# A change to a kernel

A Trainium2 kernel in raw Bass. Each change is traced through the code before it is run; then its result is given, and at the end why.

## The inputs

From the reference program:

~~~python
D_MODEL = 1024
BATCH = 1
SEQ = 512
DEPTH = 2
DEC_BATCH = 8
DEC_SEQ = 16
PAST_LEN = 256
CHUNK = 64
Q_BLOCK = 128
N_A = DEPTH // 2
N_B = DEPTH - N_A
SB_HEADS = 16
SB_HEAD_DIM = D_MODEL // SB_HEADS
SB_WIDTH = SB_HEADS * SB_HEAD_DIM
DA_HEADS = 8
DA_HEAD_DIM = D_MODEL // (2 * DA_HEADS)
DA_V_DIM = 2 * DA_HEAD_DIM
DA_WIDTH = DA_HEADS * DA_V_DIM
DA_QK_WIDTH = DA_HEADS * 2 * DA_HEAD_DIM
ROT_DIM = DA_HEAD_DIM // 4
ROPE_THETA = 500000.0
NORM_EPS = 1e-6
MASK_VALUE = -1e30
kernel_name = "yoco_stickbreak_diffattn_stream_step"
_drawn_inputs = setup_inputs
def setup_inputs(seed: int = 0) -> dict:
    key = jax.random.key(seed)
    ks = jax.random.split(key, 32)
    f32 = jnp.float32
    D = D_MODEL
    sd = D ** -0.5
    def nrm(k, shape, s=1.0):
        return jax.random.normal(k, shape, f32) * s
    def gain(k, shape):
        return 1.0 + 0.05 * jax.random.normal(k, shape, f32)
    return {
        "x_prompt": nrm(ks[0], (BATCH, SEQ, D)),
        "x_sample": nrm(ks[1], (DEC_BATCH, DEC_SEQ, D)),
        "c_prompt": nrm(ks[2], (BATCH, D)),
        "c_sample": nrm(ks[3], (DEC_BATCH, D)),
        "cache_a_k": nrm(ks[4], (N_A, DEC_BATCH, PAST_LEN, SB_HEADS, SB_HEAD_DIM)),
        "cache_a_v": nrm(ks[5], (N_A, DEC_BATCH, PAST_LEN, SB_HEADS, SB_HEAD_DIM)),
        "cache_b_k": nrm(ks[6], (DEC_BATCH, PAST_LEN, DA_HEADS, 2, DA_HEAD_DIM)),
        "cache_b_v": nrm(ks[7], (DEC_BATCH, PAST_LEN, DA_HEADS, DA_V_DIM)),
        "ln_pre_a": gain(ks[8], (N_A, D)),
        "ln_post_a": gain(ks[9], (N_A, D)),
        "mod_w_a": nrm(ks[10], (N_A, D, 3 * D), sd),
        "mod_b_a": nrm(ks[11], (N_A, 3 * D), 0.02),
        "w_in_a": nrm(ks[12], (N_A, D, 4 * SB_WIDTH), sd),
        "w_out_a": nrm(ks[13], (N_A, SB_WIDTH, D), SB_WIDTH ** -0.5),
        "ln_kv": gain(ks[14], (D,)),
        "mod_w_kv": nrm(ks[15], (D, 2 * D), sd),
        "mod_b_kv": nrm(ks[16], (2 * D,), 0.02),
        "w_kv_b": nrm(ks[17], (D, DA_QK_WIDTH + DA_WIDTH), sd),
        "ln_pre_b": gain(ks[18], (N_B, D)),
        "ln_post_b": gain(ks[19], (N_B, D)),
        "mod_w_b": nrm(ks[20], (N_B, D, 3 * D), sd),
        "mod_b_b": nrm(ks[21], (N_B, 3 * D), 0.02),
        "w_in_b": nrm(ks[22], (N_B, D, DA_QK_WIDTH + DA_WIDTH), sd),
        "w_out_b": nrm(ks[23], (N_B, DA_WIDTH, D), DA_WIDTH ** -0.5),
        "lambda_q1": nrm(ks[24], (N_B, DA_HEAD_DIM), 0.1),
        "lambda_k1": nrm(ks[25], (N_B, DA_HEAD_DIM), 0.1),
        "lambda_q2": nrm(ks[26], (N_B, DA_HEAD_DIM), 0.1),
        "lambda_k2": nrm(ks[27], (N_B, DA_HEAD_DIM), 0.1),
        "subln_b": gain(ks[28], (N_B, DA_V_DIM)),
    }
def setup_inputs(seed=0):
    import zlib
    import numpy as np
    out = dict(_drawn_inputs(seed))
    spreads = {}
    factors = {'mod_b_kv': 2.701, 'lambda_q1': 5.746, 'lambda_k1': 8.0}
    for name, (base, spread) in spreads.items():
        noise = np.random.default_rng([zlib.crc32(name.encode()), seed]).standard_normal(out[name].shape)
        drawn = base * np.exp(spread * noise) if base else spread * noise
        out[name] = __import__('jax').numpy.asarray(drawn.astype(out[name].dtype))
    for name, factor in factors.items():
        out[name] = (out[name] * factor).astype(out[name].dtype)
    return out
~~~

## The kernel

This version passes the check below. Parts that the changes do not touch are left out, as marked.

~~~python
import math
from contextlib import ExitStack
import numpy as np
import concourse.bass as bass
from concourse import mybir
from concourse.alu_op_type import AluOpType as ALU
F32 = mybir.dt.float32
BF16 = mybir.dt.bfloat16
F32R = mybir.dt.float32r
ACT = mybir.ActivationFunctionType
AX = mybir.AxisListType
P = 128
D = 1024
KT = D // P
SEQ = 512
NT = SEQ // P
NSEQ = 8
NEW = 16
TT = NT + 1
TOK = TT * P
PAST = 256
PK = PAST // P
KEYS = PAST + NEW
PAIRS = 8
HD = 64
CHUNK = 64
NC = 512
ROWS = 1 + NSEQ
# ... lines 29 to 31 left out
ROT = HD // 4
HALF = ROT // 2
LAMBDA_INIT = 0.8 - 0.6 * math.exp(-0.3)
HEAD = 8
UNITS = [(h, i) for i in (3, 2, 1, 0) for h in (0, 1)]
KB = 256
C_ID, C_SEL, C_EXP, C_EXS, C_COS, C_SIN, C_M0, C_M1 = 0, 128, 137, 265, 393, 433, 473, 474
# ... lines 39 to 46 stand in the diff
        t[p % 32 == r, C_SEL + r] = 1.0
        t[(p % 32 == r) & (p < HD), C_SE2 + r] = 1.0
        t[(p % 32 == r) & (p >= HD), C_SE2 + ROWS + r] = 1.0
# ... lines 50 to 52 left out
    inv = np.float32(500000.0) ** (-np.arange(0, ROT, 2, dtype=np.float32) / np.float32(ROT))
    for i in range(TT):
        pos = (P * i + p) if i < NT else PAST + p % NEW
# ... lines 56 to 61 stand in the diff
    for g in range(2):
        t[p, C_PAIR + P * g + NEW * (4 * g + p // 32) + p % NEW] = 1.0
    return t
def mask_table():
    q, k = np.arange(P)[:, None], np.arange(P)[None, :]
    return np.concatenate([
        np.where(k < q, 0.0, NEG), np.where(k // HD <= q // HD, 0.0, NEG),
        np.where(np.arange(NEW)[None, :] < q % NEW, 0.0, NEG), np.eye(P)], axis=1).astype(np.float32)
def build(nc, i, o):
    ctx = ExitStack()
    with ctx:
        def sb(name, shape, dt=F32):
            return ctx.enter_context(nc.sbuf_tensor(name, shape, dt))
        def sem(name):
            return ctx.enter_context(nc.semaphore(name))
# ... lines 77 to 84 left out
        X, RA, RB, RC, RD, KN = (region(20) for _ in range(6))
        X_r, RA_r = (rounded[:, 20 * KB * n:20 * KB * (n + 1)] for n in range(2))
        WR, RH = region(16), region(5)
# ... lines 88 to 91 left out
        def sub(r, a, n):
            return r[:, int(a * KB):int(a * KB) + n]
# ... lines 94 to 107 left out
        mask_sb, mask_da = maskb[:, 0:P], maskb[:, P:2 * P]
        mask_new, identb = maskb[:, 2 * P:2 * P + NEW], maskb[:, 2 * P + NEW:]
# ... lines 110 to 113 left out
        small = sb("small", [P, 64])
# ... lines 115 to 122 left out
        NF = len(PIECES)
        X_ORDER = [NT] + list(range(NT))
        first = [cut(r, a, k=KT, n=2 * P * (k1 - k0)) for (r, a), (k0, k1) in
# ... lines 126 to 133 left out
        kT, qT, v, knat, qnat = feat(RA), feat(RB), tok(RC), tok(RD), tok(KN)
        gT = [feat(RD), feat(RC)]
        xh2, hkv32, hb32 = tok(RC), feat(RD), feat(RB)
        kbT, qbT, vb, kbn, qbn, obuf = feat(RA), feat(RB), tok(RD), tok(KN), tok(X), tok(X)
# ... lines 138 to 141 left out
        pr, wT = cut(KN, 0, b=2, c=2, n=NC), cut(KN, 8, b=2, n=NC)
# ... lines 143 to 155 left out
        vnewb = [qbT[:, 2 * b:2 * b + 2, 0:SEQ] for b in range(2)]
        ktcb = [cut(KN, 8.5 * b, k=PAIRS, n=KEYS) for b in range(2)]
        qbb = cut(KN, 17, k=PAIRS, n=32)
        WTW = P + NEW
# ... lines 160 to 166 stand in the diff
            "av": i["cache_a_v"].rearrange("a s (k p) (c h) d -> (a s) p k c (h d)", p=P, c=2),
            "bk": i["cache_b_k"].rearrange("s (k p) (a h) c d -> s p k a (h c d)", p=P, a=2),
# ... lines 169 to 191 left out
        chunks = [("aq", wa, 0), ("aq", wa, 1), ("ak", wa, 2), ("ak", wa, 3), ("av", wa, 4), ("av", wa, 5),
                  ("ya", woa, 0), ("ya", woa, 1),
                  ("bk", wkv, 0), ("bk", wkv, 1), ("bv", wkv, 2), ("bv", wkv, 3), ("bq", wb, 0), ("bq", wb, 1),
                  ("yb", wob, 0), ("yb", wob, 1)]
        SL = 4
# ... lines 197 to 204 stand in the diff
            return [NT] + list(range(NT)) if ci in (YA, YA + 1) else list(range(TT))
        def weight_slot(n):
# ... lines 207 to 209 left out
        for ci, (kind, _, _) in enumerate(chunks):
# ... lines 211 to 237 left out
        for ci in range(YA):
# ... lines 239 to 253 left out
        s_const, s_mask, s_c, s_vec, s_lam_in = (sem(n) for n in ("const_in", "mask_in", "c_in", "vectors_in", "lambda_in"))
        s_x = [sem(f"x_in{t}") for t in range(TT)]
        s_spread = sem("spread_rounded")
        s_maskb, s_silu_c, s_cz, s_lam, s_lamx = (sem(n) for n in (
            "masks_cast", "silu_c", "c_zeroed", "lambda_dots", "lambda_exp"))
        s_gb, s_first = sem("gate_vectors_in"), [sem(f"first_in{n}") for n in range(NF)]
        s_w, s_mw = [sem(f"weights_in{b}") for b in range(2)], [sem(f"mod_weights_in{b}") for b in range(2)]
        s_whi_k, s_wlo_k = sem("w_high_one_k"), sem("w_low_one_k")
        s_whi, s_wlo, s_wu = sem("w_high"), sem("w_low"), sem("w_slot_used")
        s_mu, s_macc, s_msum, s_mout, s_mdone = (sem(n) for n in (
            "mod_slot_used", "mod_first_summed", "mod_partial_read", "mod_out", "mod_read"))
        s_dve = sem("dve_chain")
        s_ss, s_sqrt, s_rstd, s_xh0, s_xh = (sem(n) for n in (
            "squares_summed", "sqrt_done", "rstd_ready", "normed_first", "normed_dve"))
        NORM_DVE = [NT] + list(range(NT))
        s_tr, s_trA, s_trV = sem("transposed"), sem("transposed_read_act"), sem("transposed_read_dve")
        s_pj, s_pjA, s_pjV = sem("projected"), sem("projected_read_act"), sem("projected_read_dve")
# ... lines 271 to 276 stand in the diff
        s_gact, s_gate = sem("gate_silu"), sem("gated")
        s_zero = sem("zeroed")
        a_gs, a_gg, s_gs = sem("a_gate_sigmoid"), sem("a_gate_silu"), sem("samples_gated")
        s_gw = [[sem(f"g_weights_in{l}{b}") for b in range(2)] for l in "ab"]
        s_ghi, s_glo, s_g, s_gr = ([sem(f"g_{n}_{l}") for l in "ab"] for n in ("w_high", "w_low", "projected", "read"))
        a_z, a_sig, a_ex, a_mul, a_t, a_at, a_av, a_or = (sem("a_" + n) for n in (
            "z_ready", "sigmoids", "scanned", "a_ready", "t_ready", "at_ready", "o_ready", "o_read"))
        c_kt, c_krA, c_krV, c_q, c_z, c_sig, c_ex, c_mul, c_t, c_at, c_av, c_or, c_ot, c_od = (sem("c_" + n) for n in (
            "k_transposed", "k_read_act", "k_read_dve", "q_staged", "z_ready", "sigmoids", "scanned",
            "a_ready", "t_ready", "at_ready", "o_ready", "o_read", "o_transposed", "o_done"))
        c_k, c_v, c_vn = ([sem(f"c_{n}_in{b}") for b in range(2)] for n in ("k", "v", "vnew"))
        b_s, b_mx, b_nb, b_p, b_rc, b_c1, b_w, b_t, b_wt, b_o, b_or = (sem("b_" + n) for n in (
            "s_ready", "max", "neg_max", "p_ready", "reciprocal", "coefficient", "w_ready", "t_ready",
            "wt_ready", "o_ready", "o_read"))
        (d_kt, d_krA, d_krV, d_q, d_s, d_mx, d_nb, d_p, d_rc, d_rs, d_cm, d_wt, d_wtr, d_o, d_or) = (
            sem("d_" + n) for n in ("k_transposed", "k_read_act", "k_read_dve", "q_staged", "s_ready",
                                    "max", "neg_max", "p_ready", "reciprocal", "row_scale", "combiner", "wt_ready",
                                    "wt_read", "o_ready", "o_read"))
        d_k, d_v, d_vn, d_out = ([sem(f"d_{n}{b}") for b in range(2)] for n in ("k_in", "v_in", "vnew_in", "o_out"))
        s_osq, s_oss, s_ov, s_osr, s_og, s_oin, s_out = (sem(n) for n in (
# ... lines 297 to 308 left out
        def wait_read(eng, ci, t):
            for e, v_ in freed[ci, t]:
                eng.wait_ge({"act": s_pjA, "dve": s_pjV}[e], v_)
        def wait_chunk_read(eng, ci):
            for t in (TT - 2, TT - 1):
                wait_read(eng, ci, t)
        ALL = [("s", 0), ("s", 1)] + [("p", k) for k in range(KT)]
        ENTRY = [("s", 0), ("s", 1), ("h", (0, 0)), ("h", (0, 1)), ("h", (0, 2)), ("h", (1, 0)), ("h", (1, 1)), ("h", (1, 2)),
                 ("h", (0, 3)), ("h", (1, 3))]
# ... lines 318 to 324 stand in the diff
        def piece_of(k):
# ... lines 326 to 332 stand in the diff
            tr_of[st] = []
            for g, grp in enumerate(groups):
                engines = ["dve"] if st == "og" or grp[0] == "q" else ["act"] if st in ("xa", "xb") else [("act", "dve")[g % 2]]
                tr_of[st].append((len(uses), grp))
                uses.append((engines, banks[g % len(banks)]))
# ... lines 338 to 342 left out
        def wait_group_read(eng, st, grp):
            wait_tr_read(eng, next(n for n, g in tr_of[st] if g == grp))
# ... lines 345 to 349 left out
        def tr_dst(dst, grp):
            kind, k = grp
# ... lines 352 to 362 left out
        beside = {}
        start_steps = {(1, 1): [("first", 2)], (1, 3): [("second", 2)], (1, 4): [("turn", 4), ("turn", 5)],
                       (2, 1): [("turn", 6)], (2, 3): [("first", 3)], (3, 0): [("second", 3)], (3, 1): [("turn", 7)],
                       (3, 2): [("turn", 8)], (4, 0): [("turn", 9), ("first", 4)], (4, 2): [("second", 4)],
                       (4, 3): [("turn", 10)], (5, 0): [("turn", 11)], (5, 3): [("turn", 12)]}
        for k, idx in ((0, 4), (0, 5), (1, 6), (1, 7), (3, 8), (3, 9)):
            beside.setdefault((YB, k), []).append(("og", idx))
        for idx in range(len(ALL)):
            beside.setdefault((A0 + 4, idx + 1) if idx < 7 else (A0 + 5, idx - 6), []).append(("ka", idx))
# ... lines 372 to 379 stand in the diff
        def split_ready(eng, name, k):
# ... lines 381 to 383 left out
            elif name == "ya":
# ... lines 385 to 390 left out
        def h_columns(name):
            return slice(0, SEQ if name in ("ya", "yb") else TOK)
        tr_out = {"ka": kT, "qa": qT, "kb": kbT, "q1b": qbT}
        def beside_slot(n):
            return [g for k in (2 * (n % SL), 2 * (n % SL) + 1) for g in beside.get((n // SL, k), []) if g[0] in tr_out]
        turned = [("k", 0, c) for c in range(4)]
        for s in range(NSEQ):
# ... lines 398 to 403 stand in the diff
        def bank_b(use):
# ... lines 405 to 407 left out
        def _(sp):
            sp.dma_start(cin, i["cT"]).then_inc(s_c, 16)
            sp.dma_start(const[:, 0:C_EXP], i["consts"][:, 0:C_EXP]).then_inc(s_const, 16)
# ... lines 411 to 448 left out
            sp.dma_start(const[:, C_EXP:C_N], i["consts"][:, C_EXP:C_N]).then_inc(s_const, 16)
# ... lines 450 to 466 left out
            def gates(l, slots, between):
                def one(p):
                    sp.dma_start(wraw[p % 2].rearrange("p (k n) -> p k n", k=KT), gcols[l][:, :, P * p:P * (p + 1)])\
# ... lines 470 to 477 stand in the diff
                    between(p)
# ... lines 479 to 518 left out
            for pos, t in enumerate(tiles(YA + 1)):
                if pos == 3:
                    load(SL * B0 + 2)
                    load(SL * B0 + 3)
                sp.wait_ge(s_x2, pos + 1)
# ... lines 524 to 529 stand in the diff
            def load_vb(s, b):
                sp.wait_ge(d_o, s + (HEAD - 1))
                for k in range(PK):
# ... lines 533 to 539 stand in the diff
                    sp.wait_ge(b_s, HEAD + NT * 4)
                    load_vb(0, 0)
            gates(1, SL * YB, early_b)
            sp.wait_ge(s_glo[1], HEAD + PAIRS)
            sp.dma_start(kcb[0], caches["bk"][0]).then_inc(d_k[0], 16)
            sp.wait_ge(b_s, HEAD + NT * PAIRS)
# ... lines 546 to 570 left out
        def _(pool):
            for s in (c_q, d_q):
                pool.sem_inc(s, HEAD)
            zeros = [0]
# ... lines 575 to 619 left out
        def _(act):
# ... lines 621 to 730 left out
            def read_group(stage, idx, dst):
                n, grp = tr_of[stage][idx]
                if "act" in uses[n][0]:
                    act.wait_ge(s_tr, n + 1)
                    nc.scalar.activation(tr_dst(dst, grp), tr_bank(n, grp), ACT.Copy).then_inc(s_trA, 1)
# ... lines 736 to 774 left out
            def read_g(l, p, half):
                act.wait_ge(s_g[l], p * 2 + (HEAD + half + 1))
                nc.scalar.activation(gT[l][:, p, 320 * half:320 * (half + 1)], ps[7][:, 0:320], ACT.Copy).then_inc(s_gr[l], 1)
# ... lines 778 to 827 left out
            def split_samples(src, ready):
                for j in range(2):
                    ready(j)
                    part = (slice(None), slice(4 * j, 4 * j + 4), slice(SEQ, TOK))
# ... lines 832 to 865 left out
            nc.scalar.activation(small[:, 2:4], small[:, 0:2], ACT.Exp).then_inc(s_lamx, 1)
            stream(B0, YB, SL, gates=1)
# ... lines 868 to 877 stand in the diff
                w = P * (NT - u)
# ... lines 879 to 881 left out
            def read_o(p, u):
                act.wait_ge(b_o, p * NT + (HEAD + u + 1))
                nc.scalar.activation(obuf[:, NT - 1 - u, bass.ts(p, P)], ps[6][:, 0:P], ACT.Copy,
                                     scale=small[:, 34 + 4 * u:35 + 4 * u]).then_inc(b_or, 1)
            def pair_b(p, b, more):
                for u in range(NT):
                    if u < NT - 1:
                        exps(p, u + 1)
                    elif more:
                        exps(p + 1, 0)
                    read_wt(p, u)
                    if u:
                        read_o(p, u - 1)
                    if u == 1:
# ... lines 896 to 914 stand in the diff
                    act.wait_ge(d_wt, s + HEAD)
                    nc.scalar.activation(spr[:, g, :], ps[2 + g][:, 0:KEYS], ACT.Exp, bias=small[:, 18 + g:19 + g],
                                         scale=SCALE, accum_out=small[:, 20 + g:21 + g]).then_inc(d_p, 1)
# ... lines 918 to 976 left out
        def _(dve):
            chain = [0]
            def link(ins):
                chain[0] += 1
                ins.then_inc(s_dve, 1)
                dve.wait_ge(s_dve, chain[0])
# ... lines 983 to 1147 left out
            def b_mods(s):
                if s % 2 == 0:
                    samples_mod(hb32, hb32, s // 2, 4).then_inc(s_hb, 1)
                for k in (2 * s, 2 * s + 1):
                    prompt_mod(hb32, hb32, k, slice(0, SEQ), 4).then_inc(s_hb, 1)
            def read(ci):
                kind, c = chunks[ci][0], chunks[ci][2]
# ... lines 1155 to 1163 left out
                for t in range(TT):
                    for e, v_ in freed[ci, t]:
# ... lines 1166 to 1173 stand in the diff
                    dve.wait_ge(s_tr, n + 1)
                    nc.vector.tensor_copy(tr_dst(dst, grp), tr_bank(n, grp)).then_inc(s_trV, 1)
            def g_low(l, p, b):
                dve.wait_ge(s_ghi[l], p + (HEAD + 1))
                nc.vector.tensor_tensor(whl[:, b, 1, :], wraw[b], whl[:, b, 0, :].bitcast(F32), ALU.subtract)\
                    .then_inc(s_glo[l], 1)
            def stream(c0, c1, split=1, ahead=0, gates=None):
                for n in range(SL * c0, SL * c1):
                    ci, s = divmod(n, SL)
                    if SL * c0 + split <= n + 1 < SL * c1 + ahead:
# ... lines 1184 to 1190 stand in the diff
                        g_low(gates, 0, 0)
                    if (n, 0) in task_at:
# ... lines 1193 to 1199 left out
                    if ci == B0 + 1:
                        b_mods(s)
# ... lines 1202 to 1207 stand in the diff
            def x_norm(pos):
                t = X_ORDER[pos]
# ... lines 1210 to 1246 left out
            dve.wait_ge(s_const, 32)
            dve.wait_ge(s_mask, 16)
            nc.vector.tensor_copy(spread, const[:, C_EXP:C_EXP + 2 * P]).then_inc(s_spread, 1)
            nc.vector.tensor_copy(maskb[:, :], maskf).then_inc(s_maskb, 1)
            dve.wait_ge(s_lam_in, 32)
# ... lines 1252 to 1261 stand in the diff
                x1, x2 = h4[:, :, :, 0:HALF], h4[:, :, :, HALF:ROT]
                cs, sn = (const[:, c_ + HALF * t0:c_ + HALF * t1].rearrange("p (t d) -> p t d", t=tt).unsqueeze(2)
                          .to_broadcast([P, tt, c, HALF]) for c_ in (C_COS, C_SIN))
                size = tt * c * HALF
                tm = [tmp[:, size * n_:size * (n_ + 1)].rearrange("p (t k d) -> p t k d", t=tt, k=c) for n_ in range(3)]
                nc.vector.tensor_tensor(tm[0], x1, cs, ALU.mult)
                nc.vector.tensor_tensor(tm[1], x2, sn, ALU.mult)
                link(nc.vector.tensor_tensor(tm[2], x1, sn, ALU.mult))
                link(nc.vector.tensor_tensor(x1, tm[0], tm[1], ALU.subtract))
                link(nc.vector.tensor_tensor(tm[0], x2, cs, ALU.mult))
                nc.vector.tensor_tensor(x2, tm[2], tm[0], ALU.add).then_inc(s_rot, 1)
# ... lines 1273 to 1281 left out
            def mul(p, u):
# ... lines 1283 to 1285 left out
                nc.vector.tensor_tensor(b, b, ex[:, u % 2, 0:w - 1], ALU.mult).then_inc(a_mul, 1)
# ... lines 1287 to 1337 left out
            def sample_low(src, n):
                for j in range(2):
                    dve.wait_ge(s_hhs, 2 * n + j + 1)
                    part = (slice(None), slice(4 * j, 4 * j + 4), slice(SEQ, TOK))
                    nc.vector.tensor_tensor(hlo[part], src[part], hhi[part].bitcast(F32), ALU.subtract).then_inc(s_hls, 1)
            def take_o(s):
                dve.wait_ge(c_ot, s + (HEAD + 1))
                for h in range(2):
                    rows = slice(HD * h, HD * (h + 1))
                    own = bank_a(("o", s, 0))[rows, 0:2 * P].rearrange("p (a n) -> p a n", a=PAIRS)[:, :, NEW * h:NEW * (h + 1)]
                    ins = nc.vector.tensor_copy(qT[rows, :, bass.ds(s * NEW + SEQ, NEW)], own)
# ... lines 1349 to 1369 left out
            dve.wait_ge(a_gg, HEAD + KT)
            for j in range(2):
                part = (slice(None), slice(4 * j, 4 * j + 4), slice(SEQ, TOK))
                nc.vector.tensor_tensor(qT[part], qT[part], gT[0][part], ALU.mult).then_inc(s_gs, 1)
# ... lines 1374 to 1379 left out
            link(nc.vector.tensor_scalar(neglam[:, :], small[:, 10:11], -LAMBDA_INIT, None, ALU.add))
            link(nc.vector.scalar_tensor_tensor(sgn[:, :], const[:, C_M1:C_M1 + 1], neglam[:, 0:1],
                                                const[:, C_M0:C_M0 + 1], ALU.mult, ALU.add))
            stream(B0, YB, SL, gates=1)
            dve.wait_ge(s_stored["bk"], 32)
# ... lines 1385 to 1396 stand in the diff
                l, r, c1 = 32 + 4 * u, 34 + 4 * u, 48 + u
                dve.wait_ge(b_p, p * (2 * NT) + (HEAD + 2 * u + 2))
                dve.wait_ge(b_or, p * NT + (HEAD + u + 1 - NT))
                nc.vector.reciprocal(small[:, r:r + 2], small[:, l:l + 2]).then_inc(b_rc, 1)
                dve.wait_ge(b_rc, p * NT + (HEAD + u + 1))
                nc.vector.scalar_tensor_tensor(small[:, c1:c1 + 1], small[:, l:l + 1], small[:, r + 1:r + 2], neglam[:, :],
                                               ALU.mult, ALU.mult).then_inc(b_c1, 1)
# ... lines 1404 to 1429 stand in the diff
                for g in range(2):
                    dve.wait_ge(d_s, s * 2 + (HEAD + g + 1))
                    nc.vector.tensor_reduce(small[:, 16 + g:17 + g], ps[2 + g][:, 0:KEYS], AX.X, ALU.max).then_inc(d_mx, 1)
                    dve.wait_ge(d_mx, s * 2 + (HEAD + g + 1))
                    nc.vector.tensor_scalar(small[:, 18 + g:19 + g], small[:, 16 + g:17 + g], -SCALE, None, ALU.mult)\
# ... lines 1435 to 1437 left out
                for g in range(2):
                    dve.wait_ge(d_p, s * 2 + (HEAD + g + 1))
                    nc.vector.reciprocal(small[:, 22 + g:23 + g], small[:, 20 + g:21 + g]).then_inc(d_rc, 1)
# ... lines 1441 to 1444 left out
                    nc.vector.tensor_scalar(cmat[:, g, :], const[:, C_PAIR + P * g:C_PAIR + P * (g + 1)],
                                            small[:, 24 + g:25 + g], None, ALU.mult).then_inc(d_cm, 1)
            def head_sums(t):
                dve.wait_ge(s_osq, t + (HEAD + 1))
                out = osum[:, bass.ts(t, PAIRS)]
                nc.vector.tensor_reduce(out, osq.rearrange("p c (h e) -> p c h e", e=P), AX.X, ALU.add).then_inc(s_oss, 1)
            def head_variance(c0, c1):
                dve.wait_ge(s_oss, HEAD + c1)
                c = slice(PAIRS * c0, PAIRS * c1)
                nc.vector.tensor_scalar(osum[:, c], osum[:, c], 1.0 / P, EPS, ALU.mult, ALU.add).then_inc(s_ov, 1)
# ... lines 1455 to 1458 left out
            def head_norm(t, a=0, b=2):
                half = PAIRS // 2
# ... lines 1461 to 1509 left out
        def _(pe):
# ... lines 1511 to 1565 left out
            def turn(stage, idx):
                src = tr_src[stage]
                n, (kind, k) = tr_of[stage][idx]
                same = [m for m in range(n) if uses[m][1] == uses[n][1]]
                if same:
                    wait_tr_read(pe, same[-1])
                if stage == "og":
                    pe.wait_ge(s_og, 2 * (NT if kind == "p" else TT))
                for b in range(PIECES[k][1] - PIECES[k][0] if kind == "q" else 4):
                    if kind == "h":
                        t, f = 2 * k[0] + b % 2, 2 * k[1] + b // 2
                    else:
                        t, f = (b, k) if kind == "p" else (NT, PIECES[k][0] + b if kind == "q" else 4 * k + b)
                    if stage == "xa":
                        if idx == 1 and t == X_ORDER[-1]:
                            keep_warm(ps[0], 7)
                        pe.wait_ge(s_xh0, X_ORDER.index(t) + 1)
                    if stage == "og" and t == NT:
                        f = 2 * (f % 4) + f // 4
                    if stage == "xb":
                        pe.wait_ge(s_xh, NORM_DVE.index(t) + 1)
                    last = tp(ps[uses[n][1]][:, P * b:P * (b + 1)], src[:, t, P * f:P * (f + 1)], ident)
                last.then_inc(s_tr, 1)
# ... lines 1589 to 1591 left out
            def project(ci, name):
# ... lines 1593 to 1614 left out
                for step, (k, t) in enumerate(steps):
# ... lines 1616 to 1643 left out
                        pe.wait_ge(s_hls, (2 if name == "yb" else 0) + k // 4 + 1)
                    if k == 0 and ci:
# ... lines 1646 to 1652 stand in the diff
                        last = parts(ps[t][:, :], (hhi[:, k, tt], hlo[:, k, tt]), w, k == 0, k == KT - 1)
                    if k == KT - 1:
                        last.then_inc(s_pj, 1)
                    if step < ends[k]:
                        continue
                    if kk and s < SL - 1:
                        last.then_inc(s_wu, 1)
                    for m in batches_at.get((n, kk), ()):
                        side_mods(m)
                    if (n, kk) in task_at:
                        if task_at[n, kk] == NF:
                            wait_stage_read(pe, "xa")
                            pe.wait_ge(s_const, 32)
                        second(task_at[n, kk])
            pe.wait_ge(s_silu_c, 1)
            pe.wait_ge(s_const, 16)
# ... lines 1669 to 1679 left out
            def gate(l, p, b, n):
                half, kq = divmod(n, 4)
# ... lines 1682 to 1686 left out
                for k in (2 * kq, 2 * kq + 1):
                    tt = slice(320 * half, 320 * (half + 1))
                    last = parts(ps[7][:, 0:320], (w[0][:, k, :], w[1][:, k, :]), (hhi[:, k, tt], hlo[:, k, tt]),
# ... lines 1690 to 1702 left out
            def turn_a(p, u):
# ... lines 1704 to 1706 left out
                for j in range(q + 1):
                    last = tp(ps[4 + u % 2][:, P * j:P * (j + 1)], beta[:, u % 4, P * j:P * (j + 1)], ident)
# ... lines 1709 to 1759 left out
            def scores_s(s, ktcs, b, q, k_read, staged, ready, free, add_mask):
# ... lines 1761 to 1763 left out
                for g in range(2):
                    pe.wait_ge(free, s * 2 + (HEAD + g - 1))
                    for j in range(4):
                        last = mm(ps[2 + g][32 * j:32 * j + 32, 0:KEYS], q[:, 4 * g + j, :], ktcs[b][:, 4 * g + j, :],
# ... lines 1768 to 1774 left out
            def turn_o(s, b):
                pe.wait_ge(c_or, s + (HEAD + 1))
                read_a(*(turned[-2] if s == NSEQ - 1 else turned[turned.index(("o", s, 0)) - 3]))
                for g in range(2):
                    last = tp(bank_a(("o", s, 0))[:, P * g:P * (g + 1)], so[:, b, P * g:P * (g + 1)], ident)
                last.then_inc(c_ot, 1)
            def sample_a(s, b, more, first=False):
# ... lines 1782 to 1785 left out
                for g in range(2):
                    pe.wait_ge(c_mul, s * 2 + (HEAD + g + 1))
                    pe.wait_ge(c_at, s * 2 + (HEAD + g - 1))
                    for k in range(3):
                        w = P if k < 2 else NEW
                        last = tp(ps[4 + g][0:w, P * k:P * (k + 1)], sbeta[:, g, P * k:P * k + w], ident)
# ... lines 1792 to 1797 left out
                for k in range(3):
                    w = P if k < 2 else NEW
                    for g in range(2):
                        if k == 0:
                            pe.wait_ge(c_at, s * 2 + (HEAD + g + 1))
                        for j in range(4):
                            pair = slice(P * (4 * g + j), P * (4 * g + j + 1))
                            v_ = vc[b][:, k, g, P * j:P * (j + 1)] if k < 2 else vnew[b][0:NEW, pair]
                            last = mm(ps[6][32 * j:32 * j + 32, P * g:P * (g + 1)], sAT[0:w, g, k, 32 * j:32 * j + 32], v_,
                                      start=k == 0 and g == 0, stop=k == 2, skip_group_check=True)
                last.then_inc(c_av, 1)
# ... lines 1809 to 1818 left out
                project(ci, "ya")
# ... lines 1820 to 1833 stand in the diff
            def turn_b(p, u):
                pe.wait_ge(b_w, p * NT + (HEAD + u + 1))
                pe.wait_ge(b_wt, p * NT + (HEAD + u - 1))
                for j in range(NT - u):
                    last = tp(ps[4 + u % 2][:, P * j:P * (j + 1)], pr[:, u % 2, 0, P * j:P * (j + 1)], ident)
                last.then_inc(b_t, 1)
            def values_b(p, u):
                pe.wait_ge(b_wt, p * NT + (HEAD + u + 1))
                pe.wait_ge(b_or, p * NT + (HEAD + u))
                for j in range(NT - u):
                    last = mm(ps[6][:, 0:P], wT[:, u % 2, P * j:P * (j + 1)], vb[:, j, P * p:P * (p + 1)],
                              start=j == 0, stop=j == NT - 1 - u)
                last.then_inc(b_o, 1)
# ... lines 1847 to 1873 stand in the diff
            wait_stage_read(pe, "q1b")
            for u in range(2):
                wait_read(pe, YB - 1, 2 * u)
# ... lines 1877 to 1887 stand in the diff
                if more:
                    turn_k(kcb, turned_b, bank_b, read_b, d_k, 1, d_kt, s + 1)
                pe.wait_ge(d_cm, s * 2 + (HEAD + 2))
                pe.wait_ge(d_wtr, s + HEAD)
                for k in range(3):
                    w = P if k < 2 else NEW
                    for g in range(2):
                        last = mm(ps[4][0:w, P * k:P * (k + 1)], spr[:, g, P * k:P * k + w], cmat[:, g, :],
                                  start=g == 0, stop=g == 1)
                last.then_inc(d_wt, 1)
# ... lines 1898 to 1906 left out
                for k in range(3):
                    w = P if k < 2 else NEW
                    for g in range(2):
                        for j in range(4):
                            hh = 4 * g + j
                            v_ = vcb[b][:, k, g, P * j:P * (j + 1)] if k < 2 else vnewb[b][0:NEW, g, P * j:P * (j + 1)]
                            last = mm(ps[5][32 * j:32 * j + 32, P * g:P * (g + 1)], swT[0:w, k, NEW * hh:NEW * hh + 32], v_,
# ... lines 1914 to 1927 left out
def kernel(**inputs):
# ... lines 1929 to 1944 left out
    ins = {n: nc.dram_tensor(f"in_{n}", x.shape, F32, kind="ExternalInput").ap() for n, x in arrays.items()}
    outs = {n: nc.dram_tensor(f"out_{n}", shape, F32, kind="ExternalOutput").ap() for n, shape in _OUTS}
    ins["x_scratch"] = nc.dram_tensor("x_scratch", (P, TT, D), F32, kind="Internal").ap()
    ins["o_scratch"] = nc.dram_tensor("o_scratch", (NSEQ, NEW, 2, 4, P), F32, kind="Internal").ap()
# ... lines 1949 to 1951 left out
~~~

## The check

Each version is built for the chip and then run in the instruction-level simulator with its race detector on. The run must end, and the outputs must be finite and agree with the reference within bounds. A version can fail by a data race, a semaphore race, a deadlock, NaN or inf, wrong values, a read of memory that it has not written, or a refusal by the build. The simulator fills memory that was never written with NaN and refuses most reads of bytes that still belong to an earlier tile.

## Change 1, to the kernel above

~~~diff
--- before.py
+++ after.py
@@ -39,8 +39,10 @@
 C_PAIR = 475
 C_SE2 = C_PAIR + 2 * P
 C_N = C_SE2 + 2 * ROWS
+C_TURN = C_N
+C_ALL = C_TURN + 2 * SEQ
 def constant_table():
-    t = np.zeros((P, C_N), np.float32)
+    t = np.zeros((P, C_ALL), np.float32)
     p = np.arange(P)
     t[p, C_ID + p] = 1.0
     for r in range(ROWS):
@@ -56,6 +58,9 @@
         ang = pos.astype(np.float32)[:, None] * inv[None, :].astype(np.float32)
         t[:, C_COS + HALF * i:C_COS + HALF * (i + 1)] = np.cos(ang)
         t[:, C_SIN + HALF * i:C_SIN + HALF * (i + 1)] = np.sin(ang)
+    ang = np.arange(SEQ, dtype=np.float32)[None, :] * inv[p // 4 % HALF, None].astype(np.float32)
+    t[:, C_TURN:C_TURN + SEQ] = np.cos(ang)
+    t[:, C_TURN + SEQ:C_ALL] = np.sin(ang)
     comp = (p // NEW) % 2
     t[:, C_M0] = comp == 0
     t[:, C_M1] = comp == 1
@@ -160,7 +165,10 @@
         swT = cut(KN, 18, k=3, n=WTW)
         gate0 = G[0][:, :, :].rearrange("p a n -> p (a n)")
         spr, cmat, osb = cut(gate0, 0, g=2, n=KEYS), cut(gate0, 3, g=2, n=P), cut(gate0, 4, b=4, n=2 * P)
+        MOVES = 16 * 12
         osq = qbT[:, 4:6, 0:SEQ]
+        rot1, rot2, rsin1, rsin2 = (gate0[:, SEQ * n:SEQ * (n + 1)] for n in range(4))
+        tcos, tsin = (sub(RH, 2 * n, SEQ) for n in range(2))
         ps = [ctx.enter_context(nc.psum_tensor(f"bank{b}", [P, NC], F32)) for b in range(8)]
         caches = {
             "ak": i["cache_a_k"].rearrange("a s (k p) (c h) d -> (a s) p k c (h d)", p=P, c=2),
@@ -197,8 +205,8 @@
         A0, YA, B0, YB = 0, 6, 8, 14
         dst_of = {"ak": knat, "av": v, "aq": qnat, "bk": kbn, "bv": vb, "bq": qbn}
         def chunk_dst(kind, c, t):
-            if kind == "aq" and t < NT:
-                return qT[:, NT * c + t, 0:SEQ]
+            if kind in ("aq", "bq") and t < NT:
+                return (qT if kind == "aq" else qbT)[:, NT * c + t, 0:SEQ]
             return dst_of[kind][:, t, NC * (c % 2):NC * (c % 2 + 1)]
         freed, count = {}, {"act": 0, "dve": 0}
         def tiles(ci):
@@ -271,6 +279,8 @@
         s_hhi, s_hlo, s_hhs, s_hls = sem("h_high"), sem("h_low"), sem("h_high_samples"), sem("h_low_samples")
         s_stored = {n: sem("stored_" + n) for n in ("ak", "av", "bk", "bv")}
         s_rot = sem("rotated")
+        s_qmove, s_qr = sem("q_pairs_moved"), sem("q_pairs_rotated")
+        q_out = nc.dram_tensor("q_scratch", (2, 2, 2, HALF, NT, SEQ), F32, kind="Internal").ap()
         s_yv, s_ysr, s_yr, s_x2, s_xr, s_xs = (sem(n) for n in (
             "y_variance", "y_sqrt", "y_rstd", "x_updated", "x_back", "x_spilled"))
         s_ekv, s_ehi, s_elo, s_hb = (sem(n) for n in ("entry_modulated", "entry_high", "entry_low", "h_b_modulated"))
@@ -318,7 +328,6 @@
         ENTRY_TURNS = {(YA + 1, 20): (0, 1), (YA + 1, 35): (2, 3), (B0, 2): (4,), (B0, 9): (5, 6), (B0, 13): (7,), (B0, 15): (8,),
                        (B0, 17): (9,)}
         ENTRY_LOW = [0, 2, 3, 1] + list(range(4, len(ENTRY)))
-        HALVES = [[("s", 0)] + [("p", k) for k in range(4)], [("p", k) for k in range(4, KT)] + [("s", 1)]]
         OPENING = [("q", 0), ("p", 0), ("q", 1), ("p", 1)]
         for q in (2, 3, 4):
             OPENING += [("p", PIECES[q][0]), ("q", q), ("p", PIECES[q][0] + 1)]
@@ -326,7 +335,7 @@
             return next(q for q, (k0, k1) in enumerate(PIECES) if k0 <= k < k1)
         STAGES = [("xa", OPENING, (6, 7)), ("qa", ALL[:2], (6,)), ("ka", ALL, (6,)),
                   ("xb", ENTRY, (5, 6, 7)), ("kb", ALL, (5, 6, 7)),
-                  ("q1b", HALVES[0], (5, 6, 7)), ("q2b", HALVES[1], (7, 4, 6, 5, 4)),
+                  ("q1b", ALL[0:1], (5,)), ("q2b", ALL[1:2], (4,)),
                   ("og", ALL[2:] + ALL[:2], (7, 6, 5))]
         tr_of, uses = {}, []
         for st, groups, banks in STAGES:
@@ -372,8 +381,7 @@
             if idx < 2:
                 beside.setdefault((A0 + 2, idx + 1), []).append(("qa", idx))
             beside.setdefault((YB - 2, idx // 2), []).append(("kb", idx))
-        for idx in range(len(HALVES[0])):
-            beside.setdefault((YB - 1, idx + 3), []).append(("q1b", idx))
+        beside[YB - 1, 3] = [("q1b", 0)]
         LATE_SLOT = SL * YB + 2
         H_BASE = {"xa": 0, "ya": KT, "b": 2 * KT, "yb": 3 * KT}
         h_src = {"xa": h32a, "ya": feat(RB), "b": hb32, "yb": gT[1]}
@@ -398,6 +406,9 @@
             turned += [("k", s + 1, c) for c in range(4)] if s + 1 < NSEQ else []
             turned += [("o", s - 1, 0)] if s else []
         turned.append(("o", NSEQ - 1, 0))
+        PLACE = (0, 1, 3, 2)
+        def score_cols(u):
+            return slice(0, P) if u == 3 else slice(P * u, SEQ)
         turned_b = [("k", s, c) for s in range(NSEQ) for c in range(4)]
         def bank_a(use):
             return ps[7] if use == turned[-1] else ps[(0, 1, 7)[turned.index(use) % 3]]
@@ -470,8 +481,10 @@
                         .then_inc(s_gw[l][p % 2], 16)
                 sp.wait_ge(s_wlo, slots - 1)
                 one(0)
+                between(0)
                 sp.wait_ge(s_wlo, slots)
                 one(1)
+                between(1)
                 for p in range(2, PAIRS):
                     sp.wait_ge(s_glo[l], HEAD + p - 1)
                     one(p)
@@ -524,6 +537,26 @@
                 sp.dma_start(x_scratch[:, t, :], x[:, t, :]).then_inc(s_xs, 16)
             for n in range(SL * B0 + 4, SL * YB):
                 load(n)
+            sp.dma_start(RH[:, 0:2 * SEQ], i["consts"][:, C_TURN:C_ALL]).then_inc(s_const, 16)
+            def qb_rows(h, n, c):
+                return qbT[HD * c + HALF * n:HD * c + HALF * (n + 1), 4 * h:4 * (h + 1), 0:SEQ]
+            def gather(h):
+                wait_chunk_read(sp, YB - 2 + h)
+                for n in range(2):
+                    for c in range(2):
+                        sp.dma_start(q_out[h, n, c], qb_rows(h, n, c)).then_inc(s_qmove, 16)
+                sp.wait_ge(s_qmove, MOVES * h + 64)
+                for n, part in enumerate((rot1, rot2)):
+                    sp.dma_start(part[HD * h:HD * (h + 1), :], q_out[h, n].rearrange("c r p n -> (c r p) n")).then_inc(s_qmove, 16)
+            def put_back(h):
+                sp.wait_ge(s_qr, 2 * (h + 1))
+                for n, part in enumerate((rot1, rot2)):
+                    sp.dma_start(q_out[h, n].rearrange("c r p n -> (c r p) n"), part[HD * h:HD * (h + 1), :]).then_inc(s_qmove, 16)
+                sp.wait_ge(s_qmove, MOVES * h + 128)
+                for n in range(2):
+                    for c in range(2):
+                        sp.dma_start(qb_rows(h, n, c), q_out[h, n, c]).then_inc(s_qmove, 16)
+            gather(0)
             def load_kb(s, b):
                 sp.wait_ge(d_kt, s * 4 + (HEAD - 4))
                 sp.dma_start(kcb[b], caches["bk"][s]).then_inc(d_k[b], 16)
@@ -533,7 +566,14 @@
                     sp.dma_start(vcb[b][:, k], caches["bv"][s, :, k]).then_inc(d_v[b], 16)
                 sp.dma_start(vnewb[b][0:NEW], bv_rows[s].rearrange("q (c n) -> q c n", c=2)).then_inc(d_vn[b], 16)
             def early_b(p):
-                if p == 2:
+                if p == 0:
+                    put_back(0)
+                elif p == 1:
+                    sp.wait_ge(b_s, HEAD + 1)
+                    gather(1)
+                elif p == 3:
+                    put_back(1)
+                elif p == 2:
                     sp.dma_start(kcb[1], caches["bk"][1]).then_inc(d_k[1], 16)
                 elif p == 6:
                     sp.wait_ge(s_stored["bv"], 32)
@@ -868,10 +908,10 @@
             act.wait_ge(s_stored["bk"], 32)
             def exps(p, u):
                 w = P * (NT - u)
-                act.wait_ge(b_nb, p * NT + (HEAD + u + 1))
+                act.wait_ge(b_nb, p * NT + (HEAD + (1, 3, 4, 4)[u]))
                 act.wait_ge(b_t, p * NT + (HEAD + u - 1))
                 for c in range(2):
-                    nc.scalar.activation(pr[:, u % 2, c, 0:w], ps[2 * (u % 2) + c][:, SEQ - w:SEQ], ACT.Exp,
+                    nc.scalar.activation(pr[:, u % 2, c, 0:w], ps[2 * (u % 2) + c][:, score_cols(u)], ACT.Exp,
                                          bias=small[:, 16 + 4 * u + c:17 + 4 * u + c], scale=SCALE,
                                          accum_out=small[:, 32 + 4 * u + c:33 + 4 * u + c]).then_inc(b_p, 1)
             def read_wt(p, u):
@@ -896,19 +936,16 @@
                         read_g(1, p, 0)
                         if more:
                             g_high(1, p + 1, 1 - b)
+                read_g(1, p, 1)
                 if more:
                     read_o(p, NT - 1)
-                read_g(1, p, 1)
-            read_group("q2b", 0, qbT)
             exps(0, 0)
-            for idx in range(1, NT):
-                read_group("q2b", idx, qbT)
             with act.Fori(0, PAIRS // 2 - 1) as it:
                 for b in range(2):
                     pair_b(it * 2 + b, b, True)
             pair_b(PAIRS - 2, 0, True)
             pair_b(PAIRS - 1, 1, False)
-            read_group("q2b", NT, qbT)
+            read_group("q2b", 0, qbT)
             def exps_s(s):
                 for g in range(2):
                     act.wait_ge(d_nb, s * 2 + (HEAD + g + 1))
@@ -1166,8 +1203,6 @@
                         if e == "dve":
                             dve.wait_ge(s_pj, TT * ci + t + 1)
                             nc.vector.tensor_copy(chunk_dst(kind, c, t), ps[t][:, :]).then_inc(s_pjV, 1)
-                    if ci == YB - 1 and t < NT:
-                        rotate_tile(t)
             def read_group(stage, idx, dst):
                 n, grp = tr_of[stage][idx]
                 if "dve" in uses[n][0]:
@@ -1184,7 +1219,7 @@
                         w_low(n + 1)
                     if n == SL * (YB - 1):
                         wait_chunk_read(dve, YB - 2)
-                        rotate(qbn, gate0, 0, PAIRS)
+                        rotate(qbn, X, 0, PAIRS, NT, TT)
                     for stage, idx in beside_slot(n):
                         read_group(stage, idx, tr_out[stage])
                     if gates is not None and n == SL * c1 - 1:
@@ -1202,6 +1237,9 @@
                     if ci == 11:
                         h_low("b", 2 * s)
                         h_low("b", 2 * s + 1)
+                    if n == SL * (YB - 1) + 1:
+                        for step in range(6):
+                            turn_pairs(0, step)
                     if n == SL * 10 - 1:
                         wait_chunk_read(dve, 9)
                         rotate(kbn, gate0, 0, 2 * PAIRS)
@@ -1252,10 +1290,22 @@
             link(nc.vector.tensor_tensor(lamv[:, 0:3:2, :], lamv[:, 0:3:2, :], lamv[:, 1:4:2, :], ALU.mult))
             nc.vector.tensor_reduce(small[:, 0:2], lamv[:, 0:3:2, :], AX.X, ALU.add).then_inc(s_lam, 1)
             link(nc.vector.tensor_scalar(subs[:, :], subs[:, :], 1.0 - LAMBDA_INIT, None, ALU.mult))
-            def rotate_tile(t):
-                wait_read(dve, YB - 1, t)
-                dve.wait_ge(s_rot, 2 + t)
-                rotate(qbn, gate0[:, 3 * PAIRS * HALF * t:], PAIRS, 2 * PAIRS, t, t + 1)
+            def turn_pairs(h, step):
+                a = slice(HD * h, HD * (h + 1))
+                if step == 0:
+                    dve.wait_ge(s_const, 48)
+                    dve.wait_ge(s_qmove, MOVES * h + 96)
+                    nc.vector.tensor_tensor(rsin1[a], rot1[a], tsin[a], ALU.mult)
+                elif step == 1:
+                    link(nc.vector.tensor_tensor(rsin2[a], rot2[a], tsin[a], ALU.mult))
+                elif step == 2:
+                    nc.vector.tensor_tensor(rot1[a], rot1[a], tcos[a], ALU.mult)
+                elif step == 3:
+                    link(nc.vector.tensor_tensor(rot2[a], rot2[a], tcos[a], ALU.mult))
+                elif step == 4:
+                    nc.vector.tensor_tensor(rot1[a], rot1[a], rsin2[a], ALU.subtract).then_inc(s_qr, 1)
+                else:
+                    nc.vector.tensor_tensor(rot2[a], rot2[a], rsin1[a], ALU.add).then_inc(s_qr, 1)
             def rotate(a, tmp, c0, c1, t0=0, t1=TT):
                 c, tt = c1 - c0, t1 - t0
                 h4 = a[:, t0:t1, HD * c0:HD * c1].rearrange("p t (k d) -> p t k d", d=HD)
@@ -1385,12 +1435,12 @@
             def maxes(p, u):
                 w = P * (NT - u)
                 mx, nb = small[:, 12:14], small[:, 16 + 4 * u:18 + 4 * u]
-                dve.wait_ge(b_s, p * NT + (HEAD + u + 1))
-                dve.wait_ge(b_nb, p * NT + (HEAD + u))
+                dve.wait_ge(b_s, p * NT + (HEAD + (1, 3, 4, 3)[u]))
+                dve.wait_ge(b_nb, p * NT + (HEAD + PLACE[u]))
                 for c in range(2):
-                    ins = nc.vector.tensor_reduce(small[:, 12 + c:13 + c], ps[2 * (u % 2) + c][:, SEQ - w:SEQ], AX.X, ALU.max)
+                    ins = nc.vector.tensor_reduce(small[:, 12 + c:13 + c], ps[2 * (u % 2) + c][:, score_cols(u)], AX.X, ALU.max)
                 ins.then_inc(b_mx, 1)
-                dve.wait_ge(b_mx, p * NT + (HEAD + u + 1))
+                dve.wait_ge(b_mx, p * NT + (HEAD + PLACE[u] + 1))
                 nc.vector.tensor_scalar(nb, mx, -SCALE, None, ALU.mult).then_inc(b_nb, 1)
             def combine(p, u):
                 w = P * (NT - u)
@@ -1404,26 +1454,31 @@
                 dve.wait_ge(b_c1, p * NT + (HEAD + u + 1))
                 nc.vector.scalar_tensor_tensor(pr[:, u % 2, 0, 0:w], pr[:, u % 2, 1, 0:w], small[:, c1:c1 + 1],
                                                pr[:, u % 2, 0, 0:w], ALU.mult, ALU.add).then_inc(b_w, 1)
-            def pair_b(p, b, more, first=False):
+            def pair_b(p, b, more, p_turn=None):
                 for u in range(NT):
                     combine(p, u)
-                    if first and u == 0:
-                        maxes(0, 1)
-                        read_group("q2b", 3, qbT)
+                    if p_turn is not None and u + 4 * p_turn >= 2:
+                        turn_pairs(1, u + 4 * p_turn - 2)
                     if u == 2 and more:
                         g_low(1, p + 1, 1 - b)
-                    if u < 2:
-                        maxes(p, u + 2)
-                    elif more:
-                        maxes(p + 1, u - 2)
-            maxes(0, 0)
-            read_group("q2b", 1, qbT)
+                    if u == 0:
+                        maxes(p, 2)
+                    if u == 2 and more:
+                        maxes(p + 1, 0)
+                    if u == 3 and more:
+                        maxes(p + 1, 1)
+                        maxes(p + 1, 3)
+            for u in (0, 1, 3):
+                maxes(0, u)
             for b in range(2):
-                pair_b(b, b, True, first=b == 0)
+                pair_b(b, b, True, p_turn=b)
             with dve.Fori(1, PAIRS // 2 - 1) as it:
                 for b in range(2):
                     pair_b(it * 2 + b, b, True)
-            rotate_tile(NT)
+            wait_read(dve, YB - 1, NT)
+            dve.wait_ge(s_rot, 2)
+            dve.wait_ge(s_qmove, 2 * MOVES)
+            rotate(qbn, gate0, PAIRS, 2 * PAIRS, NT, TT)
             pair_b(PAIRS - 2, 0, True)
             pair_b(PAIRS - 1, 1, False)
             def soft_s(s, tile=None):
@@ -1646,7 +1701,7 @@
                         wait_read(pe, ci - 1, t)
                     w = [weight_slot(n)[:, a, :].rearrange("p (k n) -> p k n", k=2)[:, kk, :] for a in range(2)]
                     tt = slice(P * t, P * (t + 1))
-                    if chunks[ci][0] == "aq" and t < NT:
+                    if chunks[ci][0] in ("aq", "bq") and t < NT:
                         wf = [part[:, P * t:P * (t + 1)] for part in w]
                         last = parts(ps[t][:, :], wf, (hhi[:, k, 0:SEQ], hlo[:, k, 0:SEQ]), k == 0, k == KT - 1)
                     else:
@@ -1820,14 +1875,20 @@
             for ci in range(B0, YB):
                 project(ci, "kv" if ci < B0 + 4 else "b")
             def scores_b(p, u):
+                pe.wait_ge(b_p, p * (2 * NT) + (HEAD + 2 * u - 2))
+                if p % 4 == 0 and u == 0:
+                    pe.wait_ge(s_qmove, MOVES * (p // 4 + 1))
+                score_tiles(p, u)
+                if u == 1:
+                    score_tiles(p, 3)
+            def score_tiles(p, u):
                 q = NT - 1 - u
-                w = P * (q + 1)
-                pe.wait_ge(b_p, p * (2 * NT) + (HEAD + 2 * u - 2))
+                w, a = P * (q + 1), score_cols(u).start
                 for half in range(2):
                     n = w - CHUNK * (1 - half)
                     for c in range(2):
                         rows = slice(HD * c, HD * (c + 1))
-                        last = mm(ps[2 * (u % 2) + c][CHUNK * half:CHUNK * (half + 1), SEQ - w:SEQ - w + n],
+                        last = mm(ps[2 * (u % 2) + c][CHUNK * half:CHUNK * (half + 1), a:a + n],
                                   qbT[rows, p, P * q + CHUNK * half:P * q + CHUNK * (half + 1)], kbT[rows, p, 0:n],
                                   start=True, stop=True, skip_group_check=True)
                 last.then_inc(b_s, 1)
@@ -1847,27 +1908,21 @@
             def pair_b(p, b, more):
                 for u in range(NT):
                     if (p, u) == (0, 0):
-                        wait_group_read(pe, "q2b", HALVES[1][0])
                         gate(1, p, b, 2 * u)
-                    if u < 2:
-                        scores_b(p, u + 2)
-                    elif more:
+                    if u == 0:
+                        scores_b(p, 2)
+                    elif u > 1 and more:
                         scores_b(p + 1, u - 2)
-                    if (p, u) == (0, 0):
-                        wait_group_read(pe, "q2b", HALVES[1][1])
-                    else:
+                    if (p, u) != (0, 0):
                         gate(1, p, b, 2 * u)
-                    if (p, u) == (0, 1):
-                        wait_group_read(pe, "q2b", HALVES[1][2])
-                        wait_group_read(pe, "q2b", HALVES[1][3])
                     turn_b(p, u)
                     if u:
                         values_b(p, u - 1)
                     gate(1, p, b, 2 * u + 1)
                 if not more:
                     pe.wait_ge(b_wt, p * NT + (HEAD + NT - 1))
-                    pe.wait_ge(s_rot, 7)
-                    turn("q2b", NT)
+                    pe.wait_ge(s_rot, 3)
+                    turn("q2b", 0)
                     turn_k(kcb, turned_b, bank_b, read_b, d_k, 1, d_kt, 0, gates_read=s_gr[1])
                 values_b(p, NT - 1)
             wait_stage_read(pe, "kb")
@@ -1877,11 +1932,10 @@
                 wait_read(pe, YB - 1, 2 * u + 1)
                 for c in range(2):
                     mm(ps[2 * u + c][:, SEQ - P:SEQ], identb, mask_da, start=True, stop=True)
+                    if u == 1:
+                        mm(ps[2 * u + c][:, score_cols(3)], identb, mask_da, start=True, stop=True)
                 scores_b(0, u)
             wait_chunk_read(pe, YB - 1)
-            for idx in range(NT):
-                pe.wait_ge(s_rot, 6)
-                turn("q2b", idx)
             for p in range(PAIRS):
                 pair_b(p, p % 2, p + 1 < PAIRS)
             def sample_b(s, b, more):
~~~

### Trace

1. The diff, hunk by hunk.
- The constants gain `C_TURN` to `C_ALL`: 2×512 columns of cos and sin, row r using `inv[p // 4 % HALF]`.
- `rot1, rot2, rsin1, rsin2` are four 512-column slices of `gate0`. `tcos, tsin` are `RH` columns 0:1024.
- `chunk_dst` and the PE's `project` send "bq" tiles below NT straight into `qbT` (RB), feature-major.
- New semaphores are `s_qmove` and `s_qr`; there is a new DRAM scratch `q_out`.
- Stage q1b shrinks to one group on bank 5, q2b to one group on bank 4. `beside[YB - 1, 3]` is set and `HALVES` goes.
- `PLACE` and `score_cols` are added. Score tile 3 moves to columns 0:128 of banks 2 and 3 and is issued with tile 1.
- `gates` calls `between(0)` and `between(1)`. SP gets `gather`, `put_back` and new `early_b` branches.
- ACT changes the waits of `exps`, the order of `read_g`/`read_o`, and the q2b read.
- DVE loses `rotate_tile`, gains `turn_pairs`, and reorders `maxes`. The first qbn rotate takes `X` as scratch.
- The PE reorders its scores, adds a mask preset for tile 3, and drops the q2b waits.

2. Layout of the moved rows. `qb_rows(h, n, c)` is 8 partitions from 64c+8n, 4 pairs, 512 columns, which equals `q_out[h, n, c]` = (8, 4, 512). `"c r p n -> (c r p) n"` gives 64 rows, row = 32c+4r+p. Then `p // 4 % HALF` is r; for h=1, (64+32c+4r+p)//4 = 16+8c+r, again r mod 8. The values match x1 at features 0–7 and x2 at 8–15.

3. Arithmetic. Step 0 makes x1·sin, step 1 x2·sin with `link`, steps 2 and 3 scale in place, again with `link`, then `rot1 - rsin2` and `rot2 + rsin1`. Each in-place write follows a `link` that covers its earlier readers. All operands start at partition 0 or 64 together, so no two SBUF inputs differ in quadrant, the pattern the Trainium skill warns can hang. `link` uses a Python count; `turn_pairs` is called only outside `Fori`, so the count holds.

4. `s_qmove` values. Half 0: four DMAs to 64 (waited), two to 96 (DVE waits), two to 128 (SP waits), four to 192 (PE waits). Can half 1's increments meet a half 0 wait? `gather(1)` follows `sp.wait_ge(b_s, HEAD + 1)`; the first `b_s` above HEAD comes from `score_tiles(0, 0)`, after the PE's wait for 192. Half 1 then runs 256, 288, 320, 384 in the same manner. Every wait asks for the full total of the DMAs issued so far, as the Trainium skill requires, since partial counts say nothing about which bytes landed.

5. `s_const` gains a third DMA, and DVE waits for 48. The printed waits for 16 and 32 belong to the opening, long before SP has issued `load(55)`. No ambiguity arises there.

6. Does SP meet DVE in a cycle at n=53? DVE performs `w_low(54)` before `turn_pairs(0, 0)`, which waits for 96. SP needs to have issued load 55; with two raw buffers that needs slot 53 lowered, done at n=52, and then chunk 12 read, which DVE has passed by the rotate at n=52. Then `one(0)`, `put_back(0)` (`s_qr` 2 from n=53), then `one(1)`. No cycle.

7. Half 1. DVE takes steps 0 and 1 in pair 0 (u=2, 3) and 2–5 in pair 1. Step 0 waits for 288, supplied after `b_s` HEAD+1. `put_back(1)` at p=3 waits `s_qr` 4; before it SP has issued `one(2)` and `one(3)`, so `g_low` for pair 2 in pair 1 is fed. The PE first needs 384 for `scores_b(4, 0)`, in pair 3 at u=2. No cycle.

8. Score order. `b_s` order per pair is tiles 0, 1, 3, 2; `maxes` waits (1, 3, 4, 3). `b_nb` order is 0, 1, 3, 2; `PLACE` is (0, 1, 3, 2) and `exps` waits (1, 3, 4, 4). Do DVE and ACT collide on bank 2 or 3? `exps(p, 1)` waits for 3, so both `maxes` of those banks are finished. DVE's issue order is u=0: 2; u=2: next 0; u=3: next 1, 3, which agrees. The last pair skips the next ones.

9. Bank reuse by the PE. `scores_b(p, 0)` waits `b_p` 8p-2: `exps(p-1, 2)` is done. `scores_b(p, 1)` waits 8p: `exps(p-1, 3)` is done, which covers tiles 1 and 3. `scores_b(p, 2)` waits 8p+2: `exps(p, 0)` is done. For p=0 the base HEAD passes these. Banks 0–3 are safe.

10. Does the persistent mask survive? Tile 3 writes rows 0–63 only at columns 0:64, so the masked block is 64:128, preset by `mm(ps[2 * u + c][:, score_cols(3)], identb, mask_da...)`. Tile 1 spans 128:512, so it leaves that block alone. `start=True` clears written-bits, not data, by the Trainium skill.

11. The other banks. q2b on bank 4 follows `b_wt` HEAD+3, so tile 2's reading is done; q1b on bank 5 is waited by `wait_stage_read(pe, "q1b")`. Both groups have g=0, hence ACT reads them, and ACT has `read_group("q2b", 0, qbT)`. Bank 7, now written by `gate` without the q2b wait, was last used by kb, waited earlier. `read_g(1, p, 1)` ahead of `read_o`: gate n=7 is issued before `values_b(p, 3)`, so ACT cannot starve.

12. `s_rot`: kb makes 1, the first qbn rotate 2, the last 3. The waits for 2 and 3 agree.

13. Bytes. RB held `hb32`; chunk 12 output depends on all of hhi and hlo, hence on the reads of `hb32`. `gate0` was already scratch to 1920 columns and spr/osb reach 2048, the end of `rsin2`. The first rotate now uses `X[:, 0:192]`, tile 0 of qbn, which chunks 12 and 13 no longer write; qbn tile 4 starts at 4096, no overlap. The last rotate writes `gate0` only after `s_qmove` 384. `load_vb(0, 0)` overwrites `qbT` pairs 0–1 after `b_s` HEAD+16, still the count that completes pair 3.

14. Lines left out: who last uses `RH` before SP's unguarded load of `C_TURN` and until pair 1, which wait covers the spill of X tile 0 on DVE, and what gates(0)'s `between` does for 0 and 1. These cannot be judged from the page.

15. Weighing. No printed line shows a fault. The riskiest new access is the DMA round trip of `qbT` rows beside the PE's score reads, closed by `pe.wait_ge(s_qmove, MOVES * (p // 4 + 1))`. The remaining doubt is `RH`. The expected outcome is a pass.

Verdict before the run: it passes the check (chance of passing: 77 in 100).

### Result

The version passed the check. It also gave the right result on a Trainium2 chip.

## Why change 1 passed

A near version failed with a semaphore race:

~~~text
SemaphoreRace: SP (I-393) increments semaphore 157:q_pairs_moved from 192 to 208 and is not ordered after PE (I-8522)'s wait for it >= 192, which can be met by SP (I-385) (incremented it to 144), SP (I-386) (incremented it to 160), SP (I-387) (incremented it to 176), SP (I-388) (incremented it to 192) and also by SP (I-386) (incremented it to 160), SP (I-387) (incremented it to 176), SP (I-388) (incremented it to 192) and this update: on hardware the wait may pass after either.
~~~

From that version to this one:

~~~diff
--- before.py
+++ after.py
@@ -570,4 +570,5 @@
                     put_back(0)
                 elif p == 1:
+                    sp.wait_ge(b_s, HEAD + 1)
                     gather(1)
                 elif p == 3:
~~~

The riskiest point is the shared count `s_qmove`. Half 0 issues twelve DMAs of 16, so the PE waits for exactly 192 in `pe.wait_ge(s_qmove, MOVES * (p // 4 + 1))`. The next increments come from `gather(1)` on SP, which nothing else printed orders after that wait.

The line `sp.wait_ge(b_s, HEAD + 1)` does so: `b_s` first rises above HEAD in `score_tiles(0, 0)`, which the PE issues after the wait for 192. The last put-back DMAs of half 0 are therefore all counted before half 1 can add.

The near version lacked only that line. Its message names SP (I-393) raising the count from 192 to 208, unordered with PE (I-8522): without that update the four put-back DMAs I-385 to I-388 meet 192, but an early completion from half 1 could stand in for the first of them, I-385. Pair 0 could then read rows not yet returned.

The rule comes from the message: a wait must not be satisfiable by different increments. The Trainium skill's DMA page gives the hardware ground, since two DMAs in flight on one semaphore can fill each other's count. The near version was not run on a chip; the passing one gave the right result there.

The trace in hindsight. Step 4 decided it: it asked whether half 1's increments can meet a half 0 wait and closed that with `sp.wait_ge(b_s, HEAD + 1)`.

Step 9 is false in "For p=0 the base HEAD passes these": for u=2 the wait is HEAD+2, which needs the two increments of `exps(0, 0)`; only u=0 (HEAD-2) and u=1 (HEAD) pass at the base. Step 11 is false in "q2b on bank 4 follows `b_wt` HEAD+3": with p=7 the wait is 28+HEAD+3, HEAD+31.

Step 14 left the last use of `RH`, the spill of X tile 0 and the first gates' `between` to left-out lines; the pass settles these as clean for the checker. Step 6 rested on the left-out `load`.

To carry over. When two rounds of DMAs share one semaphore and another engine waits for the first round's total, check that the issuing engine's second round is ordered after that wait or after the first round's increments, for example by waiting for something that engine signals only after its own wait, or for the first round's total itself.
